# A change to a kernel

A Trainium2 kernel in raw Bass. Each change is traced through the code before it is run; then its result is given, and at the end why.

## The inputs

From the reference program:

~~~python
D_MODEL = 1024
BATCH = 1
SEQ = 512
DEPTH = 1
GRID_W = 64
N_MEM = 256
D_HYENA = 512
HYENA_GROUPS = 8
HYENA_ORDER = 2
SHORT_CONV = 3
FILTER_BANDS = 16
FILTER_EMB = 1 + 2 * FILTER_BANDS
FILTER_FF = 64
DECAY_TARGET = 1e-2
FAST_DECAY_PCT = 0.3
SLOW_DECAY_PCT = 1.5
N_Q_HEADS = 8
N_KV_HEADS = 2
HEAD_DIM = 64
D_ATTN = N_Q_HEADS * HEAD_DIM
D_KV = N_KV_HEADS * HEAD_DIM
Q_BLOCK = 128
ROPE_THETA = 10000.0
D_MIX = D_HYENA + D_ATTN
D_IN = (HYENA_ORDER + 1) * D_HYENA + D_ATTN + 2 * D_KV
MEM_HEADS = 4
MEM_HEAD_DIM = 128
D_MEM_ATTN = MEM_HEADS * MEM_HEAD_DIM
N_GROUPS = 4
EXPERTS_PER_GROUP = 4
N_EXPERTS = N_GROUPS * EXPERTS_PER_GROUP
TOP_K = 2
D_EXPERT = 512
EPS = 1e-6
kernel_name = 'hybrid_hyena_gqa_hmoe_encoder'
~~~

The reference program's inputs, by name, type and shape:

~~~text
x: float32 [1, 512, 1024]
mem: float32 [1, 256, 1024]
norm_mix: float32 [1, 1024]
w_in: float32 [1, 1024, 2304]
hyena_short_w: float32 [1, 3, 1536]
hyena_short_b: float32 [1, 1536]
filt_w1: float32 [1, 33, 64]
filt_b1: float32 [1, 64]
filt_w2: float32 [1, 64, 64]
filt_b2: float32 [1, 64]
filt_w3: float32 [1, 64, 2048]
filt_sin_freq: float32 [1, 2, 64]
hyena_skip: float32 [1, 2, 512]
attn_q_norm: float32 [1, 64]
attn_k_norm: float32 [1, 64]
out_norm_hyena: float32 [1, 512]
out_norm_attn: float32 [1, 512]
w_out: float32 [1, 1024, 1024]
norm_xattn: float32 [1, 1024]
norm_mem: float32 [1, 1024]
w_q_mem: float32 [1, 1024, 512]
w_k_mem: float32 [1, 1024, 512]
w_v_mem: float32 [1, 1024, 512]
mem_q_norm: float32 [1, 128]
mem_k_norm: float32 [1, 128]
w_o_mem: float32 [1, 512, 1024]
norm_moe: float32 [1, 1024]
w_router_grp: float32 [1, 1024, 4]
b_router_grp: float32 [1, 4]
w_router_exp: float32 [1, 1024, 16]
b_router_exp: float32 [1, 16]
w_gate: float32 [1, 16, 1024, 512]
w_up: float32 [1, 16, 1024, 512]
w_down: float32 [1, 16, 512, 1024]
~~~

## The kernel

This version passes the check below. Parts that the changes do not touch are left out, as marked.

~~~python
from contextlib import ExitStack
import numpy as np
import concourse.bass as bass
from concourse import mybir
F32 = mybir.dt.float32
F32R = mybir.dt.float32r
I32 = mybir.dt.int32
ALU = mybir.AluOpType
ACT = mybir.ActivationFunctionType
AX = mybir.AxisListType
P = 128
T, D = 512, 1024
TT, KT = T // P, D // P
# ... lines 14 to 17 left out
HALF = T // 2
NQ, NKV, HD = 8, 2, 64
MH, MHD = 4, 128
NG, EPG = 4, 4
NE = NG * EPG
FE = 512
FB, FF = 33, 64
EPS = 1e-6
NB = 28
MAXB = 24
SPARE = 2 * T
# ... lines 29 to 34 stand in the diff
COLS = {}
_at = 0
for _name, _n in (("norm_mix", KT), ("norm_xattn", KT), ("norm_mem", KT), ("norm_moe", KT),
                  ("short_w", 3 * 12), ("short_b", 12), ("skip", 2 * CT), ("hyena_norm", CT),
# ... lines 39 to 42 left out
ROWS = {}
_at = 0
for _name, _n in (("gq", HD), ("gk", HD), ("gmq", MHD), ("gmk", MHD), ("b_router", NG + NE),
                  ("first4", 4), ("expert", NE), ("extra", 8)):
# ... lines 47 to 90 left out
def build(nc, a, out, rec_dram, xn_dram, y_dram):
    with ExitStack() as ctx:
        base = nc.sbuf_base + (-nc.sbuf_base) % 64
        used = []
        def at(name, kb, shape, dt=F32):
            return nc.alloc_sbuf_tensor_at(name, shape, dt, offset=base + int(kb * KB))
# ... lines 97 to 119 left out
        dft = at("dft", 104, [P, 2, 4, HALF])
        idft = at("idft", 112, [P, 2, 4, HALF])
# ... lines 122 to 141 left out
        x2 = at("x2", 120, [P, TT, D])
        yT_hi = at("yT_hi", 136, [P, KT, T], F32R)
        yT_lo = at("yT_lo", 64, [P, KT, T], F32R)
# ... lines 145 to 150 left out
        xn = at("xn", 80, [P, TT, D])
        mq = at("mq", 152, [P, TT, 512])
        mqT = at("mqT", 160, [P, MH, T])
        mpT = at("mpT", 176, [P, MH, MT, T])
# ... lines 155 to 166 stand in the diff
        meta_i = at("meta_i", 185, [P, 2, 2], I32)
        meta_g = at("meta_g", 185.125, [P, 2, 1])
        gather_i = at("gather_i", 185.25, [P, 2, 1], I32)
        e_tab = at("e_tab", 185.5, [1, 32], I32)
        slot_i = at("slot_i", 186, [P, 2, TT], I32)
        wr = at("wr", 187, [P, KT, NG + NE])
        rec = at("rec", 188, [P, 2, TT, 4])
# ... lines 174 to 176 left out
        ident = at("ident", 201, [P, P])
        ones = at("ones", 201.5, [P, P])
        blk = at("blk", 202, [P, P])
        tri = at("tri", 202.5, [P, P])
        small = at("small", 203, [P, 400])
        banks = [ctx.enter_context(nc.psum_tensor(f"bank{b}", [P, 512], F32)) for b in range(8)]
        def sem(name):
            return ctx.enter_context(nc.semaphore(name))
        jobs = psum_jobs()
        number, place, uses = {}, {}, [0] * 8
        turn, first_s = 0, jobs.index(("S", 0))
        last_s = max(n for n, j in enumerate(jobs) if j[0] == "PT")
        for n, j in enumerate(jobs):
            if j[0] == "O":
                b = 6 + j[1] % 2
            else:
                number[j] = len(number)
                span = 6 if first_s <= n <= last_s else 8
                b, turn = turn % span, (turn + 1) % span
# ... lines 196 to 199 left out
        def bank(job):
            return banks[place[job][0]]
        def wait_filled(eng, job):
            eng.wait_ge(filled, number[job] + 1)
        def free(ins, job):
            ins.then_inc(freed[place[job][0]], 1)
        def wait_freed(eng, job):
            eng.wait_ge(freed[place[job][0]], place[job][1] + 1)
        def open_bank(pe, job):
            b, use = place[job]
# ... lines 210 to 216 stand in the diff
        ring_used = sem("ring_used")
        s_hi = sem("hi_ready")
        s_xn = sem("xn_ready")
        s_arg = sem("mlp_arg_ready")
# ... lines 221 to 256 left out
        s_r4 = sem("route_expert_exp")
        s_oh = sem("onehots_ready")
        s_slot = sem("slots_ready")
        s_scat = sem("records_scattered")
# ... lines 261 to 279 stand in the diff
        def row(name):
            lo, hi = ROWS[name]
            return rows[:, lo:hi]
        w_in = a["w_in"][0].rearrange("(t p) n -> p t n", p=P)
# ... lines 284 to 303 left out
        def wait_used(eng, n):
# ... lines 305 to 307 left out
            else:
                eng.wait_ge(ring_used, sum(last_piece[p[0]] != m for m, p in enumerate(pieces[:n + 1])))
# ... lines 310 to 320 left out
        def _(sp_):
# ... lines 322 to 325 left out
            sp_.dma_start(cols[:], a["cols"]).then_inc(ld["cols"], 16)
            sp_.dma_start(zemb[:], a["zemb"]).then_inc(ld["zemb"], 16)
            sp_.dma_start(w1[:], a["filt_w1"][0]).then_inc(ld["w12"], 16)
            sp_.dma_start(w2[:], a["filt_w2"][0]).then_inc(ld["w12"], 16)
            x_src = a["x"][0].rearrange("(i p) d -> p i d", p=P)
            for n, m in enumerate((ident, ones, blk, tri)):
                sp_.dma_start(m[:], a["mats"][:, n, :]).then_inc(ld["mats"], 16)
            sp_.dma_start(mem_raw[:], a["mem"][0].rearrange("(j p) d -> p j d", p=P)).then_inc(ld["mem"], 16)
            for n in range(NSLOT):
                load_piece(n)
            for i in range(TT):
                sp_.dma_start(x_in[:, i, :], x_src[:, i, :]).then_inc(ld["x"], 16)
            sp_.dma_start(w3[:], a["filt_w3"][0]).then_inc(ld["w3"], 16)
            sp_.dma_start(decay[:], a["decay"]).then_inc(ld["decay"], 16)
            sp_.dma_start(dft[:], a["dft"]).then_inc(ld["dft"], 16)
            sp_.dma_start(rows[:], a["rows"]).then_inc(ld["rows"], 16)
            sp_.dma_start(rope[:], a["rope"]).then_inc(ld["rope"], 16)
            sp_.dma_start(idft[:], a["idft"]).then_inc(ld["idft"], 16)
            sp_.dma_start(rec_dram, a["rec_init"]).then_inc(ld["rec0"], 16)
            for n in range(NSLOT, len(pieces)):
                load_piece(n)
                if n == last_piece["kv"] + NSLOT:
                    wait_freed(sp_, ("inv", 1, CT - 1))
                    sp_.wait_ge(s_z, 2 * CT)
                    for i in range(TT):
                        sp_.dma_start(x2[:, i, :], x_src[:, i, :]).then_inc(ld["x2"], 16)
            views = [wg_v, wu_v, wd_v]
            def slot_view(s):
                return slot[s][:].rearrange("p (t n) -> p t n", t=(8, 8, 4)[s % 3])
            wait_freed(sp_, ("mk", MT - 1))
            wait_freed(sp_, ("mv", MT - 1))
# ... lines 357 to 362 stand in the diff
            sp_.wait_ge(s_store, 16 * TT)
            for s in range(3, 6):
                sp_.dma_start(slot_view(s), views[s - 3][:, 1]).then_inc(w_ld[s], 16)
            sp_.wait_ge(s_scat, 16 * 2 * TT)
# ... lines 367 to 382 stand in the diff
            for i in range(TT):
                for r in range(2):
                    sp_.dma_start(y_back[:, r, i, :], y_dram[r * T + i * P:r * T + (i + 1) * P, :])\
                        .then_inc(ld["back"], 16)
            for i in range(TT):
                sp_.wait_ge(s_fin, 2 * (i + 1))
                sp_.dma_start(out[0, i * P:(i + 1) * P, :], x2[:, i, :]).then_inc(s_out, 16)
            sp_.wait_ge(s_out, 16 * TT)
        @block.gpsimd
        def _(pool):
            steps = [0]
            def link(ins):
                steps[0] += 1
                ins.then_inc(pchain, 1)
                pool.wait_ge(pchain, steps[0])
            def filter_parts(o, t):
# ... lines 399 to 402 left out
                pool.tensor_tensor(sum_diff[o][:, 1, t, :], fwd, bwd, ALU.subtract).then_inc(s_spdm, 1)
            def spec_parts(o, f):
                pool.wait_ge(s_ke, 2 * o + f + 1)
                for c in range(2):
                    pool.tensor_tensor(spec[:, o, f, c, :], ep[:, c, :], ep[:, 2 + c, :], ALU.add)
                    last = pool.tensor_tensor(spec[:, o, f, 2 + c, :], ep[:, c, :], ep[:, 2 + c, :], ALU.subtract)
                last.then_inc(s_kab, 1)
# ... lines 410 to 433 left out
            for i in range(TT):
                pool.wait_ge(s_xn, TT + 3 + i + 1)
                pool.dma_start(xn_dram[i * P:(i + 1) * P, :], xn[:, i, :]).then_inc(s_store, 16)
            pool.wait_ge(ld["rec0"], 16)
            pool.wait_ge(s_slot, 1)
            for r in range(2):
                for i in range(TT):
                    pool.indirect_dma_start(rec_dram, bass.IndirectOffsetOnAxis(ap=slot_i[:, r, i:i + 1], axis=0),
                                            rec[:, r, i, :], None).then_inc(s_scat, 16)
            pool.wait_ge(ld["rec"], 16)
            pool.wait_ge(s_store, 16 * TT)
            pool.wait_ge(s_tab, 1)
# ... lines 446 to 452 stand in the diff
                    .then_inc(s_meta, 1)
            def gather(b, q):
                if not isinstance(b, int) or b >= 2:
                    pool.wait_ge(s_t, 2 * b - 2)
                pool.tensor_copy(gather_i[:, q, :], rec_sb[:, bass.ds(b, 1), 0:1].rearrange("p b c -> p (b c)"))\
                    .then_inc(s_gi, 1)
                pool.wait_ge(s_gi, b + 1)
                pool.sem_inc(waited_pool, 1)
                pool.indirect_dma_start(hg[q][:], None, xn_dram,
# ... lines 462 to 468 stand in the diff
                pool.sem_inc(waited_pool, 1)
                pool.indirect_dma_start(y_dram, bass.IndirectOffsetOnAxis(ap=meta_i[:, q, 0:1], axis=0),
                                        eo[q][:], None).then_inc(s_sc[q], 16)
            gather(0, 0)
# ... lines 473 to 478 left out
            nb = pool.value_load(e_tab[0:1, 31:32], min_val=0, max_val=MAXB - NE) + NE
            with pool.Fori(2, nb, 2) as b:
# ... lines 481 to 487 left out
            for q in range(2):
                pool.wait_ge(s_gath[q], (nb + 2) * 8)
        @block.scalar
        def _(act):
            steps = [0]
            def link(ins):
                steps[0] += 1
                ins.then_inc(achain, 1)
                act.wait_ge(achain, steps[0])
            def sine(j, dst):
                act.wait_ge(s_arg, j + 1)
                act.activation(dst[:], mlp_arg[:], ACT.Sin).then_inc(s_sin, 1)
            fb_flat = at("junk", 192, [P, D])[:]
            eps = small[:, 395:396]
            def rms(src, first, n, count):
                for i in range(n):
                    act.activation(fb_flat, src[:, i, :], ACT.Square, accum_out=small[:, first + i:first + i + 1])\
                        .then_inc(s_sq, 1)
                    act.wait_ge(s_sq, count - n + i + 1)
                act.activation(small[:, 16 + first:16 + first + n], small[:, first:first + n], ACT.Sqrt,
                               bias=eps, scale=1.0 / D).then_inc(s_rms, 1)
            act.wait_ge(ld["cols"], 16)
# ... lines 510 to 516 left out
            def head_rms(first, n, width, count):
                act.wait_ge(s_ms, count)
                act.activation(small[:, first:first + n], small[:, first:first + n], ACT.Sqrt, bias=eps,
                               scale=1.0 / width).then_inc(s_hrms, 1)
            def weight_hi(lo, n):
                for m in range(lo, lo + n):
# ... lines 523 to 525 left out
                    act.activation(w_hi[m % NSLOT][:], w_raw[m % NSLOT][:], ACT.Copy).then_inc(s_wh, 1)
            def split_hi(job, dst, scale=1.0):
                wait_filled(act, job)
                act.activation(dst, bank(job)[:], ACT.Copy, scale=scale).then_inc(s_hi, 1)
            def centre_tap(lo):
                for c in range(lo, lo + 4):
                    job = ("u", c)
                    wait_filled(act, job)
                    act.activation(u[:, c, :].rearrange("p (two m) -> p two m", two=2),
                                   bank(job)[:].rearrange("p (m two) -> p two m", two=2), ACT.Identity,
                                   bias=col("short_b", c), scale=col("short_w", 12 + c)).then_inc(s_conv, 1)
# ... lines 537 to 571 left out
            act.wait_ge(ld["x"], 16 * TT)
            rms(x_in, 4, TT, TT)
            act.wait_ge(ld["mem"], 16)
# ... lines 575 to 579 left out
            act.wait_ge(s_xn, TT + 1)
# ... lines 581 to 601 left out
            act.wait_ge(ld["rows"], 16)
            act.activation(row("gq"), row("gq"), ACT.Copy, scale=HD ** -0.5).then_inc(s_gq, 1)
# ... lines 604 to 652 left out
            def gqa_exp(s):
# ... lines 654 to 657 left out
                free(act.activation(pr[:, s % NPR, :], bank(("S", s))[:], ACT.Exp, bias=small[:, 100 + s:101 + s],
                                    scale=small[:, c0:c0 + 1],
# ... lines 660 to 677 left out
            def x_norm_squares(first, jobkey, count):
                for i in range(TT):
# ... lines 680 to 683 left out
                    act.wait_ge(s_sq, count + i + 1)
                    act.activation(small[:, 16 + first + i:17 + first + i], small[:, first + i:first + i + 1], ACT.Sqrt,
                                   bias=eps, scale=1.0 / D).then_inc(s_rms, 1)
# ... lines 687 to 691 left out
            act.wait_ge(s_xn, TT + 2)
# ... lines 693 to 699 left out
            def mem_exp(s):
# ... lines 701 to 704 left out
                for c in range(2):
                    ins = act.activation(pr[:, s % NPR, c * NM:(c + 1) * NM], bank(("MS", s))[:, c * NM:(c + 1) * NM], ACT.Exp,
                                         bias=small[:, 180 + 2 * s + c:181 + 2 * s + c],
                                         scale=small[:, 40 + MH * i + 2 * hp + c:41 + MH * i + 2 * hp + c],
                                         accum_out=small[:, 200 + 2 * s + c:201 + 2 * s + c])
                free(ins, ("MS", s))
            def mem_pt(s):
# ... lines 712 to 714 left out
                free(act.activation(mpT[:, 2 * hp:2 * hp + 2, :, i * P:(i + 1) * P],
                                    bank(job)[:].rearrange("p (h t n) -> p h t n", h=2, t=MT), ACT.Copy), job)
# ... lines 717 to 725 left out
            for k in range(0, KT, 2):
                wait_filled(act, ("hT", 2, k))
                free(act.activation(hT[:, k, :], bank(("hT", 2, k))[:], ACT.Copy, scale=col("norm_moe", k)), ("hT", 2, k))
            x_norm_squares(12, "wom", 10)
            act.wait_ge(s_r1, 1)
# ... lines 731 to 777 stand in the diff
            def link(ins):
                steps[0] += 1
                ins.then_inc(dchain, 1)
                dve.wait_ge(dchain, steps[0])
            def range_reduce(j):
# ... lines 783 to 786 left out
                link(dve.tensor_scalar(mlp_arg[:], bank(job)[0:FF, :], col("b1" if j == 0 else "b2", 0, FF),
                                       col("freq", j, FF), ALU.add, ALU.mult))
                link(dve.tensor_scalar(mlp_k[:], mlp_arg[:], 1.0 / (2 * np.pi), 12582912.0, ALU.mult, ALU.add))
                link(dve.tensor_scalar(mlp_k[:], mlp_k[:], 12582912.0, None, ALU.subtract))
                hi = 6.28125
                link(dve.scalar_tensor_tensor(mlp_arg[:], mlp_k[:], -hi, mlp_arg[:], ALU.mult, ALU.add))
                link(dve.scalar_tensor_tensor(mlp_arg[:], mlp_k[:], -(2 * np.pi - hi), mlp_arg[:], ALU.mult, ALU.add))
                dve.tensor_scalar(mlp_arg[:], mlp_arg[:], float(np.float32(-3.1415925)), float(np.float32(3.1415925)),
                                  ALU.max, ALU.min).then_inc(s_arg, 1)
            dve.wait_ge(ld["cols"], 16)
            def weight_lo(lo, n):
                for m in range(lo, lo + n):
                    dve.wait_ge(s_wh, m + 1)
                    slot_ = m % NSLOT
# ... lines 801 to 820 left out
            for i in range(TT):
                dve.tensor_scalar(x_in[:, i, :], x_in[:, i, :], small[:, 20 + i:21 + i], None, ALU.mult).then_inc(s_xn, 1)
            dve.wait_ge(s_rms, 2)
            dve.reciprocal(small[:, 16:18], small[:, 16:18]).then_inc(s_xn, 1)
# ... lines 825 to 830 left out
            dve.wait_ge(ld["decay"], 16)
            def filters(o, t):
# ... lines 833 to 836 left out
                if o == 0 and t == 1:
                    dve.wait_ge(s_hi, KT // 2)
# ... lines 839 to 923 left out
            def pointwise(o, f):
# ... lines 925 to 932 left out
                dve.tensor_tensor(ab[:, 3, :], ep[:, 1, :], ep[:, 3, :], ALU.subtract).then_inc(s_b, 1)
# ... lines 934 to 950 left out
                dve.tensor_tensor(s_[:, 3, :], ep[:, 2, :], ab[:, 1, :], ALU.subtract).then_inc(s_ab, 1)
# ... lines 952 to 987 left out
            dve.wait_ge(ld["rows"], 16)
            dve.wait_ge(ld["rope"], 16)
# ... lines 990 to 1047 left out
            def hyena_norm(c):
# ... lines 1049 to 1052 left out
                def pairs(ap):
# ... lines 1054 to 1104 left out
            dve.wait_ge(ld["x2"], 16 * TT)
# ... lines 1106 to 1115 left out
            dve.reciprocal(small[:, 24:28], small[:, 24:28]).then_inc(s_xn, 1)
# ... lines 1117 to 1155 left out
            for k in range(1, KT, 2):
                job = ("hT", 2, k)
                wait_filled(dve, job)
                free(dve.tensor_scalar(hT[:, k, :], bank(job)[:], col("norm_moe", k), None, ALU.mult), job)
            def R(lo, n):
                return rt[:, lo:lo + n]
            def R3(lo, w, n=TT):
                return rt[:, lo:lo + n * w].rearrange("p (t w) -> p t w", w=w)
            def bc(x, w):
                return x.unsqueeze(2).to_broadcast([P, TT, w])
# ... lines 1166 to 1173 stand in the diff
            for i in range(TT):
                ins = dve.scalar_tensor_tensor(lg[:, i, :], bank(job)[:, i * 20:(i + 1) * 20], small[:, 28 + i:29 + i],
                                               row("b_router"), ALU.mult, ALU.add)
            free(ins, job)
            wait_freed(dve, job)
            gl = lg[:, :, 0:NG]
            link(dve.tensor_reduce(R(80, 4), gl, AX.X, ALU.max))
            dve.tensor_tensor(R3(84, 4), gl, bc(R(80, 4), 4), ALU.subtract).then_inc(s_r1, 1)
            first4 = row("first4").unsqueeze(1).to_broadcast([P, TT, 4])
            def first_only(dst, x, top, scratch, scratch1):
                link(dve.tensor_tensor(dst, x, bc(top, 4), ALU.is_equal))
                link(dve.tensor_tensor(scratch, dst, first4, ALU.mult))
                link(dve.tensor_reduce(scratch1, scratch, AX.X, ALU.max))
                link(dve.tensor_tensor(dst, scratch, bc(scratch1, 4), ALU.is_equal))
            ohg = R3(120, 4)
            first_only(ohg, gl, R(80, 4), R3(136, 4), R(152, 4))
# ... lines 1190 to 1202 left out
            dve.tensor_tensor(R(200, 4), R(180, 4), R(176, 4), ALU.subtract).then_inc(s_r3, 1)
            first_only(oh2, rest, R(180, 4), R3(136, 4), R(152, 4))
            dve.wait_ge(s_r2, 1)
            link(dve.tensor_reduce(R(260, 4), R3(100, 4), AX.X, ALU.add))
            link(dve.reciprocal(R(260, 4), R(260, 4)))
            dve.wait_ge(s_r4, 1)
            link(dve.tensor_scalar(R(264, 4), R(204, 4), 1.0, None, ALU.add))
            link(dve.reciprocal(R(264, 4), R(264, 4)))
            link(dve.tensor_tensor(R(268, 4), R(260, 4), R(264, 4), ALU.mult))
            link(dve.tensor_tensor(R(272, 4), R(268, 4), R(204, 4), ALU.mult))
            E1 = rt[:, 300:364].rearrange("p (t g e) -> p t g e", t=TT, g=NG)
            E2 = rt[:, 364:428].rearrange("p (t g e) -> p t g e", t=TT, g=NG)
            for oh, E in ((oh1, E1), (oh2, E2)):
                for t in range(TT):
                    ins = dve.tensor_tensor(E[:, t], ohg[:, t, :].unsqueeze(2).to_broadcast([P, NG, EPG]),
                                            oh[:, t, :].unsqueeze(1).to_broadcast([P, NG, EPG]), ALU.mult)
            link(ins)
# ... lines 1220 to 1228 stand in the diff
                    link(dve.scalar_tensor_tensor(dst, x, float(v), dst, op, ALU.add))
            ov, inc, nxt = R(720, 16), R(736, 16), R(752, 16)
            above(ov, cnt, (128, 256, 384), ALU.is_gt, None)
            link(dve.tensor_copy(inc, ov))
            for s in (1, 2, 4, 8):
                dve.tensor_copy(nxt[:, 0:s], inc[:, 0:s])
                link(dve.tensor_tensor(nxt[:, s:], inc[:, s:], inc[:, 0:NE - s], ALU.add))
                inc, nxt = nxt, inc
            hi = R(780, 64)
            above(hi, pos, (128, 256, 384), ALU.is_ge, None)
            far, lo, blkn = R(850, 64), R(920, 64), R(990, 64)
            link(dve.scalar_tensor_tensor(lo, hi, -128.0, pos, ALU.mult, ALU.add))
            link(dve.tensor_scalar(far, hi, 0.0, None, ALU.is_gt))
            exp4 = row("expert").unsqueeze(1).to_broadcast([P, TT, NE])
            link(dve.tensor_tensor(R(1060, 16), inc, ov, ALU.subtract))
            link(dve.tensor_tensor(R(1060, 16), R(1060, 16), row("expert"), ALU.subtract))
# ... lines 1245 to 1256 left out
            for r in range(2):
                dve.tensor_copy(rec[:, r, :, 0], tok)
                dve.tensor_scalar(rec[:, r, :, 1], tok, float(r * T), None, ALU.add)
                dve.tensor_copy(rec[:, r, :, 3], tok)
                ins = dve.tensor_copy(rec[:, r, :, 2], R(268 + 4 * r, 4))
            ins.then_inc(s_slot, 1)
            tab = rt[0:1, 1300:1332]
            tot = inc[0:1, 15:16]
            cmp = rt[0:1, 1340:1468].rearrange("p (i e) -> p i e", e=NE)
            link(dve.tensor_tensor(cmp, inc[0:1, :].unsqueeze(1).to_broadcast([1, 8, NE]),
                                   rows[0:1, ROWS["extra"][0]:ROWS["extra"][1]].unsqueeze(2).to_broadcast([1, 8, NE]), ALU.is_le))
            link(dve.memset(tab, 0.0))
            dve.tensor_copy(tab[:, 0:NE], rows[0:1, ROWS["expert"][0]:ROWS["expert"][1]])
            link(dve.tensor_reduce(tab[:, NE:NE + 8], cmp, AX.X, ALU.add))
            link(dve.tensor_scalar(tab[:, NE:NE + 8], tab[:, NE:NE + 8], float(NE - 1), None, ALU.min))
            half = rt[0:1, 1480:1481]
# ... lines 1273 to 1311 stand in the diff
                dve.wait_ge(s_fin, 2 * i + 1)
                dve.tensor_tensor(x2[:, i, :], x2[:, i, :], y_back[:, 1, i, :], ALU.add).then_inc(s_fin, 1)
        @block.tensor
        def _(pe):
            def done(ins):
                ins.then_inc(filled, 1)
            def accumulate(job, dst, pairs):
                for n, (l, r) in enumerate(pairs):
                    ins = pe.matmul(dst, l, r, start=(n == 0), stop=(n == len(pairs) - 1))
                return ins
            def transposes(job, srcs, width=P):
                open_bank(pe, job)
                for n, s in enumerate(srcs):
                    ins = pe.transpose(bank(job)[:, n * width:(n + 1) * width], s, ident[:])
                done(ins)
            def mlp(j):
                job = ("mlp", j)
                open_bank(pe, job)
                if j == 0:
                    pe.wait_ge(ld["w12"], 32)
                    pe.wait_ge(ld["zemb"], 16)
# ... lines 1333 to 1340 left out
            def residual_done(key):
                def ready(k):
                    if k % (KT // 2) == 0:
                        for i in range(TT):
                            wait_freed(pe, (key, 2 * k // KT, i))
                return ready
            def chunk_jobs(name, act_hi, act_lo, weights_first=False, width=512, part=slice(None)):
                for n in range(first_piece[name], last_piece[name] + 1)[part]:
# ... lines 1349 to 1351 left out
                    for j, job in enumerate(jobs_):
                        if k0 == 0:
                            open_bank(pe, job)
                        tile_ = slice(j * P, (j + 1) * P)
# ... lines 1356 to 1400 left out
            pe.wait_ge(ld["mats"], 64)
            pe.wait_ge(ld["mem"], 16)
# ... lines 1403 to 1408 left out
            hT_jobs(0, x_in, lambda k: pe.wait_ge(s_xn, TT))
            pe.wait_ge(s_sin, 2)
            pe.wait_ge(ld["w3"], 16)
# ... lines 1412 to 1414 left out
            pe.wait_ge(ld["dft"], 16)
# ... lines 1416 to 1438 left out
            def inv_jobs(o):
                pe.wait_ge(s_ab, 2 * o + 2)
                if o == 0:
                    pe.wait_ge(ld["idft"], 16)
# ... lines 1443 to 1472 left out
            def score(s):
# ... lines 1474 to 1481 left out
                lo = HD * (h % 2)
# ... lines 1483 to 1548 left out
            for h in range(MH):
                job = ("mo", h)
                open_bank(pe, job)
                done(accumulate(job, bank(job)[:], [(mv[:, k, h * MHD:(h + 1) * MHD], mpT[:, h, k, :]) for k in range(MT)]))
# ... lines 1553 to 1556 left out
            hT_jobs(2, x2, residual_done("wom"))
            for k in range(KT):
# ... lines 1559 to 1561 left out
            pe.wait_ge(ld["wr"], 16)
            for i in range(TT):
                ins = accumulate(job, bank(job)[:, i * 20:(i + 1) * 20],
                                 [(hT[:, k, i * P:(i + 1) * P], wr[:, k, :]) for k in range(KT)])
            done(ins)
# ... lines 1567 to 1638 stand in the diff
    freq = (half + 0.5) * 2.0 * np.pi / (2 * T)
    parity = np.concatenate([t[0::2], t[1::2]])
    ang = parity[:, None] * freq[None, :]
    cs, sn = np.cos(ang), -np.sin(ang)
    dft = np.zeros((P, 2, 4, HALF))
    for par in range(2):
        for k in range(2):
            r = par * HALF + k * P
            dft[:, k, 2 * par] = cs[r:r + P]
            dft[:, k, 2 * par + 1] = sn[r:r + P]
    idft = np.zeros((P, 2, 4, HALF))
    for f in range(2):
        for par in range(2):
            r = slice(par * HALF, (par + 1) * HALF)
            idft[:, f, 2 * par] = cs[r, f * P:(f + 1) * P].T / T
# ... lines 1654 to 1666 left out
        for s, pos in enumerate((tok // 64, tok % 64)):
# ... lines 1668 to 1677 left out
    rec = np.zeros((P, NB, 4))
# ... lines 1679 to 1681 left out
_DIRECT = ["x", "mem", "w_in", "filt_w1", "filt_w2", "filt_w3", "w_out", "w_q_mem", "w_k_mem", "w_v_mem", "w_o_mem",
           "w_gate", "w_up", "w_down"]
def kernel(**inputs):
# ... lines 1685 to 1687 left out
    arrays = {k: v[k] for k in _DIRECT}
    arrays.update(_constants())
# ... lines 1690 to 1694 left out
    not_first = np.ones((P, 1), np.float32)
    not_first[0] = 0.0
    token = (np.arange(P)[:, None] + P * np.arange(TT)[None, :]).astype(np.float32)
    arrays["cols"] = np.ascontiguousarray(np.concatenate(
        [column(v[k]) for k in ("norm_mix", "norm_xattn", "norm_mem", "norm_moe", "hyena_short_w", "hyena_short_b",
                                "hyena_skip", "out_norm_hyena", "out_norm_attn", "filt_b1", "filt_b2")]
        + [column(v["filt_sin_freq"][0, j]) for j in range(2)]
        + [column(v["mem_q_norm"]), not_first, token], axis=1))
    one_row = np.concatenate([v["attn_q_norm"][0], v["attn_k_norm"][0], v["mem_q_norm"][0], v["mem_k_norm"][0],
# ... lines 1704 to 1709 stand in the diff
    nc = _bacc.Bacc("TRN2", target_bir_lowering=False, num_devices=1)
    aps = {k: nc.dram_tensor(f"in_{k}", x.shape, mybir.dt.from_np(x.dtype), kind="ExternalInput").ap()
           for k, x in arrays.items()}
    out = nc.dram_tensor("out_0_dram", (1, T, D), F32, kind="ExternalOutput").ap()
    rec_dram = nc.dram_tensor("rec_dram", (P * NB, 4), F32, kind="Internal").ap()
    xn_dram = nc.dram_tensor("xn_dram", (T, D), F32, kind="Internal").ap()
    y_dram = nc.dram_tensor("y_dram", (2 * T + P, D), F32, kind="Internal").ap()
    build(nc, aps, out, rec_dram, xn_dram, y_dram)
    r = _run(nc, [{f"in_{k}": x for k, x in arrays.items()}], core_ids=[0])
    return r.results[0]["out_0_dram"]
~~~

## The check

Each version is built for the chip and then run in the instruction-level simulator with its race detector on. The run must end, and the outputs must be finite and agree with the reference within bounds. A version can fail by a data race, a semaphore race, a deadlock, NaN or inf, wrong values, a read of memory that it has not written, or a refusal by the build. The simulator fills memory that was never written with NaN and refuses most reads of bytes that still belong to an earlier tile.

## Change 1, to the kernel above

~~~diff
--- before.py
+++ after.py
@@ -29,6 +29,8 @@
 AHEAD = 4
 MAHEAD = 3
 HN_STEP = 6
+NHI = 6
+PIECES = 12
 NSLOT = 3
 NPR = 4
 KB = 1024
@@ -155,12 +157,17 @@
         moT_hi = at("moT_hi", 104, [P, MH, T], F32R)
         moT_lo = at("moT_lo", 112, [P, MH, T], F32R)
         slot = [at(f"slot{s}", 16 * s, [P, 4096]) for s in range(6)]
+        e_hi = [at(f"e_hi{j}", 96 + 4 * j, [P, 1024], F32R) for j in range(NHI)]
+        e_lo = [at(f"e_lo{s}", 16 * s, [P, 4096], F32R) for s in range(6)]
         hg = [at(f"hg{q}", 136 + 4 * q, [P, D]) for q in range(2)]
-        hgT = [at(f"hgT{q}", 144 + 4 * q, [P, KT, P]) for q in range(2)]
-        sg = [at(f"sg{q}", 152 + 2 * q, [P, FE]) for q in range(2)]
-        ga = [at(f"ga{q}", 156 + 2 * q, [P, FE]) for q in range(2)]
-        gaT = [at(f"gaT{q}", 160 + 2 * q, [P, 4, P]) for q in range(2)]
-        eo = [at(f"eo{q}", 164 + 4 * q, [P, D]) for q in range(2)]
+        hgT_hi = at("hgT_hi", 144, [P, KT * P], F32R)
+        hgT_lo = at("hgT_lo", 148, [P, KT * P], F32R)
+        sg = at("sg", 152, [P, FE])
+        ga = at("ga", 154, [P, FE])
+        gaT_hi = at("gaT_hi", 156, [P, FE], F32R)
+        gaT_lo = at("gaT_lo", 158, [P, FE], F32R)
+        eo = [at(f"eo{q}", 160 + 4 * q, [P, D]) for q in range(2)]
+        g_moe = at("g_moe", 168, [P, D])
         y_back = at("y_back", 0, [P, 2, TT, D])
         rt = at("rt", 172, [P, 3072])
         rec_sb = at("rec_sb", 184, [P, NB, 4])
@@ -210,7 +217,7 @@
             if use:
                 pe.wait_ge(freed[b], use)
         ld = {k: sem(f"ld_{k}") for k in ("x", "mem", "cols", "rows", "rope", "mats", "w12", "w3", "zemb", "decay",
-                                          "dft", "idft", "x2", "wr", "rec0", "rec", "back")}
+                                          "dft", "idft", "x2", "g_moe", "wr", "rec0", "rec", "back")}
         ring_ld = [sem(f"ring_ld{s}") for s in range(NSLOT)]
         s_wh = sem("weight_hi_ready")
         s_wl = sem("weight_lo_ready")
@@ -261,19 +268,26 @@
         s_tab = sem("tables_ready")
         dchain, achain, pchain = sem("dve_step"), sem("act_step"), sem("pool_step")
         w_ld = [sem(f"expert_w_ld{s}") for s in range(6)]
-        s_gate, s_up, s_down0, s_down = sem("gate_done"), sem("up_done"), sem("down0_done"), sem("down_done")
+        s_ehi = sem("expert_hi_ready")
+        s_elo = sem("expert_lo_ready")
+        s_used = sem("expert_piece_used")
         s_gath = [sem(f"gathered{q}") for q in range(2)]
         s_gi = sem("gather_index_ready")
         s_t = sem("rows_transposed")
-        s_ta, s_td = sem("rowsT_evac_act"), sem("rowsT_evac_dve")
+        s_rhi, s_rlo = sem("rowsT_hi_ready"), sem("rowsT_lo_ready")
         s_silu, s_mul = sem("silu_done"), sem("act_mul_done")
-        s_at, s_ate = sem("actT_filled"), sem("actT_evac")
-        s_oa, s_od = sem("out_evac_act"), sem("out_evac_dve")
+        s_at = sem("actT_filled")
+        s_ahi, s_alo = sem("actT_hi_ready"), sem("actT_lo_ready")
+        s_oa = sem("out_evac")
         s_meta = sem("meta_ready")
         s_sc = [sem(f"rows_scattered{q}") for q in range(2)]
         s_fin = sem("sum_ready")
         s_out = sem("stored")
         waited_pool, waited_sp = sem("waited_pool"), sem("waited_sp")
+        def count(b, j):
+            return j + 1 if isinstance(b, int) and b == 0 else PIECES * b + j - 3
+        def buffer(b, j):
+            return (j if isinstance(b, int) and b == 0 else j + 8) % NHI
         def col(name, i=0, n=P):
             c = COLS[name] + i
             return cols[0:n, c:c + 1]
@@ -357,6 +371,7 @@
             wait_freed(sp_, ("mo", MH - 1))
             wait_used(sp_, len(pieces) - 1)
             sp_.dma_start(wr[:], a["w_router"]).then_inc(ld["wr"], 16)
+            sp_.dma_start(g_moe[:], a["g_moe"]).then_inc(ld["g_moe"], 16)
             for s in range(3):
                 sp_.dma_start(slot_view(s), views[s][:, 0]).then_inc(w_ld[s], 16)
             wait_freed(sp_, ("router",))
@@ -367,16 +382,22 @@
             sp_.dma_start(rec_sb[:], rec_dram.rearrange("(p b) c -> p b c", p=P)).then_inc(ld["rec"], 16)
             sp_.wait_ge(s_tab, 1)
             nb = sp_.value_load(e_tab[0:1, 31:32], min_val=0, max_val=MAXB - NE) + NE
-            with sp_.Fori(2, nb, 2) as b:
+            def expert_load(b, q, c):
+                e = sp_.value_load(e_tab[0:1, bass.ds(b, 1)], min_val=0, max_val=NE - 1)
+                sp_.wait_ge(s_used, (count(b - 2, 3), count(b - 2, 7), count(b - 1, 11))[c])
+                sp_.sem_inc(waited_sp, 1)
+                s = 3 * q + c
+                sp_.dma_start(slot_view(s), views[c][:, bass.ds(e, 1)].rearrange("p e t n -> p (e t) n"))\
+                    .then_inc(w_ld[s], 16)
+            for b, q, c in ((2, 0, 0), (2, 0, 1), (3, 1, 0), (3, 1, 1), (2, 0, 2)):
+                expert_load(b, q, c)
+            with sp_.Fori(4, nb, 2) as b:
                 for q in range(2):
-                    e = sp_.value_load(e_tab[0:1, bass.ds(b + q, 1)], min_val=0, max_val=NE - 1)
-                    for c, used_by in enumerate((s_gate, s_up, s_down)):
-                        sp_.wait_ge(used_by, b + q - 1)
-                        sp_.sem_inc(waited_sp, 1)
-                        s = 3 * q + c
-                        sp_.dma_start(slot_view(s), views[c][:, bass.ds(e, 1)].rearrange("p e t n -> p (e t) n"))\
-                            .then_inc(w_ld[s], 16)
-            sp_.wait_ge(s_down, nb)
+                    expert_load(b + q, q, 0)
+                    expert_load(b + q, q, 1)
+                    expert_load(b + q - 1, 1 - q, 2)
+            expert_load(nb - 1, 1, 2)
+            sp_.wait_ge(s_used, count(nb, 3))
             sp_.sem_inc(waited_sp, 1)
             for q in range(2):
                 sp_.wait_ge(s_sc[q], nb * 8)
@@ -446,7 +467,6 @@
             def meta(b, q):
                 if not isinstance(b, int) or b >= 2:
                     pool.wait_ge(s_oa, b - 1)
-                    pool.wait_ge(s_od, b - 1)
                     pool.wait_ge(s_sc[q], (b - q) * 8)
                 pool.tensor_copy(meta_i[:, q, 0:1], rec_sb[:, bass.ds(b, 1), 1:2].rearrange("p b c -> p (b c)"))
                 pool.tensor_copy(meta_g[:, q, :], rec_sb[:, bass.ds(b, 1), 2:3].rearrange("p b c -> p (b c)"))\
@@ -462,7 +482,6 @@
                                         bass.IndirectOffsetOnAxis(ap=gather_i[:, q, :], axis=0)).then_inc(s_gath[q], 16)
             def scatter(b, q):
                 pool.wait_ge(s_oa, b + 1)
-                pool.wait_ge(s_od, b + 1)
                 pool.wait_ge(s_meta, b + 1)
                 if not isinstance(b, int) or b >= 1:
                     pool.wait_ge(s_sc[1 - q], (b + q) * 8)
@@ -731,47 +750,60 @@
             act.activation(rt[:, 100:116], rt[:, 84:100], ACT.Exp).then_inc(s_r2, 1)
             act.wait_ge(s_r3, 1)
             act.activation(rt[:, 204:208], rt[:, 200:204], ACT.Exp).then_inc(s_r4, 1)
-            def rows_evac(b, q):
-                act.wait_ge(s_t, 2 * b + 1)
+            def hi_part(b, slot_, part, j):
+                if not isinstance(b, int) or count(b, j) > NHI:
+                    act.wait_ge(s_used, count(b, j) - NHI)
+                act.activation(e_hi[buffer(b, j)][:], slot[slot_][:, 1024 * part:1024 * (part + 1)], ACT.Copy).then_inc(s_ehi, 1)
+            def hi_parts(b, q, lo, hi):
+                for j in range(lo, hi):
+                    kind, part = j // 4, j % 4
+                    slot_ = 3 * q + kind if kind < 2 else 3 * (1 - q) + 2
+                    act.wait_ge(w_ld[slot_], (b - q) * 8 + 16 if kind < 2 else (b + q) * 8)
+                    hi_part(b, slot_, part, j)
+            def rows_hi(b):
+                act.wait_ge(s_t, 2 * b + 2)
+                for half in range(2):
+                    ins = act.activation(hgT_hi[:, 512 * half:512 * (half + 1)], banks[half][:], ACT.Copy)
+                ins.then_inc(s_rhi, 1)
+            def silu(b):
+                act.wait_ge(s_used, count(b, 3))
+                if not isinstance(b, int) or b >= 1:
+                    act.wait_ge(s_mul, b)
+                act.activation(sg[:], banks[2][:], ACT.Silu).then_inc(s_silu, 1)
+            def actT_hi(b):
+                act.wait_ge(s_at, b + 1)
+                act.activation(gaT_hi[:], banks[4][:], ACT.Copy).then_inc(s_ahi, 1)
+            def out_evac(b, q, used):
+                act.wait_ge(s_used, used)
+                act.wait_ge(s_meta, b + 1)
+                act.activation(eo[q][:, 0:512], banks[5][:], ACT.Copy, scale=meta_g[:, q, :])
+                act.activation(eo[q][:, 512:D], banks[6][:], ACT.Copy, scale=meta_g[:, q, :]).then_inc(s_oa, 1)
+            def turn(b, q):
+                hi_parts(b, q, 0, 4)
                 if not isinstance(b, int) or b >= 2:
-                    act.wait_ge(s_up, b - 1)
-                for k in range(4):
-                    ins = act.activation(hgT[q][:, k, :], banks[0][:, k * P:(k + 1) * P], ACT.Copy, scale=col("norm_moe", k))
-                ins.then_inc(s_ta, 1)
-            def silu(b, q):
-                act.wait_ge(s_gate, b + 1)
-                if not isinstance(b, int) or b >= 2:
-                    act.wait_ge(s_mul, b - 1)
-                act.activation(sg[q][:], banks[2][:], ACT.Silu).then_inc(s_silu, 1)
-            def actT_evac(b, q):
-                act.wait_ge(s_at, b + 1)
-                if not isinstance(b, int) or b >= 2:
-                    act.wait_ge(s_down, b - 1)
-                act.activation(gaT[q][:].rearrange("p k n -> p (k n)"), banks[4][:], ACT.Copy).then_inc(s_ate, 1)
-            def out_evac(b, q):
-                act.wait_ge(s_down0, b + 1)
-                act.wait_ge(s_meta, b + 1)
-                act.activation(eo[q][:, 0:512], banks[5][:], ACT.Copy, scale=meta_g[:, q, :]).then_inc(s_oa, 1)
-            rows_evac(0, 0)
-            silu(0, 0)
-            rows_evac(1, 1)
-            actT_evac(0, 0)
-            silu(1, 1)
-            rows_evac(2, 0)
-            out_evac(0, 0)
-            actT_evac(1, 1)
+                    out_evac(b - 2, q, count(b - 1, 11))
+                if not isinstance(b, int) or b >= 1:
+                    actT_hi(b - 1)
+                first = isinstance(b, int) and b == 0
+                hi_parts(b, q, 4, 8 if first else 9)
+                silu(b)
+                if not first:
+                    hi_parts(b, q, 9, PIECES)
+                rows_hi(b + 1)
+            rows_hi(0)
+            turn(0, 0)
+            turn(1, 1)
             act.wait_ge(s_tab, 1)
             nb = act.value_load(e_tab[0:1, 31:32], min_val=0, max_val=MAXB - NE) + NE
             with act.Fori(2, nb, 2) as b:
-                silu(b, 0)
-                rows_evac(b + 1, 1)
-                out_evac(b - 1, 1)
-                actT_evac(b, 0)
-                silu(b + 1, 1)
-                rows_evac(b + 2, 0)
-                out_evac(b, 0)
-                actT_evac(b + 1, 1)
-            out_evac(nb - 1, 1)
+                turn(b, 0)
+                turn(b + 1, 1)
+            out_evac(nb - 2, 0, count(nb - 1, 11))
+            actT_hi(nb - 1)
+            act.wait_ge(w_ld[5], nb * 8)
+            for j in range(4):
+                hi_part(nb, 5, j, j)
+            out_evac(nb - 1, 1, count(nb, 3))
         @block.vector
         def _(dve):
             steps = [0]
@@ -1166,8 +1198,10 @@
             dve.wait_ge(s_rms, 2 + 2 * TT)
             dve.reciprocal(small[:, 28:32], small[:, 28:32]).then_inc(s_xn, 1)
             dve.wait_ge(s_xn, TT + 3)
+            dve.wait_ge(ld["g_moe"], 16)
             for i in range(TT):
-                dve.tensor_scalar(xn[:, i, :], x2[:, i, :], small[:, 28 + i:29 + i], None, ALU.mult).then_inc(s_xn, 1)
+                dve.scalar_tensor_tensor(xn[:, i, :], x2[:, i, :], small[:, 28 + i:29 + i], g_moe[:], ALU.mult, ALU.mult)\
+                    .then_inc(s_xn, 1)
             lg = R3(0, NG + NE)
             job = ("router",)
             wait_filled(dve, job)
@@ -1220,9 +1254,17 @@
             dve.tensor_tensor(R(428, 64), R(300, 64), R(364, 64), ALU.add).then_inc(s_oh, 1)
             job = ("count",)
             wait_filled(dve, job)
-            free(dve.tensor_copy(R(500, 80), bank(job)[:, 0:80]), job)
+            free(dve.tensor_copy(rt[:, 1500:1628], bank(job)[:, 0:128]), job)
             wait_freed(dve, job)
-            pos, cnt = R(500, 64), R(564, 16)
+            within, whole = rt[:, 1500:1564], rt[:, 1564:1628]
+            ends = R(516, 64)
+            link(dve.tensor_copy(ends[:, 0:NE], whole[:, 0:NE]))
+            for i in range(1, TT):
+                link(dve.tensor_tensor(ends[:, NE * i:NE * (i + 1)], ends[:, NE * (i - 1):NE * i],
+                                       whole[:, NE * i:NE * (i + 1)], ALU.add))
+            pos, cnt = R(1640, 64), R(564, 16)
+            dve.tensor_copy(pos[:, 0:NE], within[:, 0:NE])
+            link(dve.tensor_tensor(pos[:, NE:], within[:, NE:], ends[:, 0:3 * NE], ALU.add))
             def above(dst, x, bounds, op, scratch):
                 link(dve.tensor_scalar(dst, x, float(bounds[0]), None, op))
                 for v in bounds[1:]:
@@ -1273,39 +1315,51 @@
             above(half, tot, (1, 3, 5, 7), ALU.is_ge, None)
             link(dve.tensor_scalar(tab[:, 31:32], half, 2.0, None, ALU.mult))
             dve.tensor_copy(e_tab[:], tab).then_inc(s_tab, 1)
-            def rows_evac(b, q):
-                dve.wait_ge(s_t, 2 * b + 2)
-                if not isinstance(b, int) or b >= 2:
-                    dve.wait_ge(s_up, b - 1)
-                for k in range(4, 8):
-                    ins = dve.tensor_scalar(hgT[q][:, k, :], banks[1][:, (k - 4) * P:(k - 3) * P], col("norm_moe", k), None, ALU.mult)
-                ins.then_inc(s_td, 1)
-            def act_mul(b, q):
+            def lo_part(b, slot_, part, j):
+                dve.wait_ge(s_ehi, count(b, j))
+                at_ = slice(1024 * part, 1024 * (part + 1))
+                dve.tensor_tensor(e_lo[slot_][:, at_], slot[slot_][:, at_], e_hi[buffer(b, j)][:].bitcast(F32), ALU.subtract)\
+                    .then_inc(s_elo, 1)
+            def lo_parts(b, q, lo, hi):
+                for j in range(lo, hi):
+                    kind = j // 4
+                    lo_part(b, 3 * q + kind if kind < 2 else 3 * (1 - q) + 2, j % 4, j)
+            def rows_lo(b):
+                dve.wait_ge(s_rhi, b + 1)
+                for half in range(2):
+                    at_ = slice(512 * half, 512 * (half + 1))
+                    ins = dve.tensor_tensor(hgT_lo[:, at_], banks[half][:], hgT_hi[:, at_].bitcast(F32), ALU.subtract)
+                ins.then_inc(s_rlo, 1)
+            def act_mul(b):
                 dve.wait_ge(s_silu, b + 1)
-                dve.wait_ge(s_up, b + 1)
-                if not isinstance(b, int) or b >= 2:
-                    dve.wait_ge(s_at, b - 1)
-                dve.tensor_tensor(ga[q][:], sg[q][:], banks[3][:], ALU.mult).then_inc(s_mul, 1)
-            def out_evac(b, q):
-                dve.wait_ge(s_down, b + 1)
-                dve.wait_ge(s_meta, b + 1)
-                dve.tensor_scalar(eo[q][:, 512:D], banks[6][:], meta_g[:, q, :], None, ALU.mult).then_inc(s_od, 1)
+                dve.wait_ge(s_used, count(b, 7))
+                if not isinstance(b, int) or b >= 1:
+                    dve.wait_ge(s_at, b)
+                dve.tensor_tensor(ga[:], sg[:], banks[3][:], ALU.mult).then_inc(s_mul, 1)
+            def actT_lo(b):
+                dve.wait_ge(s_ahi, b + 1)
+                dve.tensor_tensor(gaT_lo[:], banks[4][:], gaT_hi[:].bitcast(F32), ALU.subtract).then_inc(s_alo, 1)
+            def turn(b, q):
+                lo_parts(b, q, 0, 4)
+                if not isinstance(b, int) or b >= 1:
+                    actT_lo(b - 1)
+                if isinstance(b, int) and b == 0:
+                    lo_parts(b, q, 4, 8)
+                else:
+                    lo_parts(b, q, 4, PIECES)
+                act_mul(b)
+                rows_lo(b + 1)
             dve.wait_ge(s_tab, 1)
-            rows_evac(0, 0)
-            act_mul(0, 0)
-            rows_evac(1, 1)
-            act_mul(1, 1)
-            rows_evac(2, 0)
-            out_evac(0, 0)
+            rows_lo(0)
+            turn(0, 0)
+            turn(1, 1)
             nb = dve.value_load(e_tab[0:1, 31:32], min_val=0, max_val=MAXB - NE) + NE
             with dve.Fori(2, nb, 2) as b:
-                act_mul(b, 0)
-                rows_evac(b + 1, 1)
-                out_evac(b - 1, 1)
-                act_mul(b + 1, 1)
-                rows_evac(b + 2, 0)
-                out_evac(b, 0)
-            out_evac(nb - 1, 1)
+                turn(b, 0)
+                turn(b + 1, 1)
+            actT_lo(nb - 1)
+            for j in range(4):
+                lo_part(nb, 5, j, j)
             dve.wait_ge(ld["back"], 16 * 2 * TT)
             for i in range(TT):
                 dve.tensor_tensor(x2[:, i, :], x2[:, i, :], y_back[:, 0, i, :], ALU.add).then_inc(s_fin, 1)
@@ -1567,72 +1621,72 @@
             job = ("count",)
             open_bank(pe, job)
             pe.wait_ge(s_oh, 1)
-            for i in range(TT + 1):
-                pairs = [(ones[:], rt[:, 428 + NE * j:428 + NE * (j + 1)]) for j in range(i)]
-                if i < TT:
-                    pairs += [(tri[:], rt[:, 428 + NE * i:428 + NE * (i + 1)])]
-                ins = accumulate(job, bank(job)[:, i * NE:(i + 1) * NE], pairs)
-            done(ins)
+            pe.matmul(bank(job)[:, 0:64], tri[:], rt[:, 428:492], start=True, stop=True)
+            done(pe.matmul(bank(job)[:, 64:128], ones[:], rt[:, 428:492], start=True, stop=True))
             for b in range(7):
                 pe.wait_ge(freed[b], uses[b])
             pe.wait_ge(s_tab, 1)
-            def view(s):
-                return slot[s][:].rearrange("p (t n) -> p t n", t=(8, 8, 4)[s % 3])
             def rows_T(b, q):
                 pe.wait_ge(s_gath[q], (b - q) * 8 + 16)
                 if not isinstance(b, int) or b >= 1:
-                    pe.wait_ge(s_ta, b)
-                    pe.wait_ge(s_td, b)
+                    pe.wait_ge(s_rlo, b)
                 for half in range(2):
                     for k in range(4):
                         c = 4 * half + k
                         ins = pe.transpose(banks[half][:, k * P:(k + 1) * P], hg[q][:, c * P:(c + 1) * P], ident[:])
                     ins.then_inc(s_t, 1)
+            def three(dst, act_hi, act_lo, w_hi_, w_lo_, first, last):
+                pe.matmul(dst, act_hi, w_hi_, start=first, stop=False)
+                pe.matmul(dst, act_hi, w_lo_, start=False, stop=False)
+                return pe.matmul(dst, act_lo, w_hi_, start=False, stop=last)
             def gate_up(b, q):
-                pe.wait_ge(s_ta, b + 1)
-                pe.wait_ge(s_td, b + 1)
+                pe.wait_ge(s_rlo, b + 1)
                 if not isinstance(b, int) or b >= 1:
                     pe.wait_ge(s_mul, b)
-                for c, sem_ in ((0, s_gate), (1, s_up)):
-                    pe.wait_ge(w_ld[3 * q + c], (b - q) * 8 + 16)
-                    w = view(3 * q + c)
-                    accumulate(None, banks[2 + c][:], [(hgT[q][:, k, :], w[:, k, :]) for k in range(KT)]).then_inc(sem_, 1)
-            def acts_T(b, q):
+                for j in range(8):
+                    kind, part = j // 4, j % 4
+                    pe.wait_ge(s_elo, count(b, j))
+                    for kk in range(2):
+                        k = 2 * part + kk
+                        tile_, cols_ = slice(k * P, (k + 1) * P), slice(kk * 512, (kk + 1) * 512)
+                        lo_ = slice(k * 512, (k + 1) * 512)
+                        ins = three(banks[2 + kind][:], hgT_hi[:, tile_], hgT_lo[:, tile_], e_hi[buffer(b, j)][:, cols_],
+                                    e_lo[3 * q + kind][:, lo_], k == 0, k == KT - 1)
+                    ins.then_inc(s_used, 1)
+            def acts_T(b):
                 pe.wait_ge(s_mul, b + 1)
                 if not isinstance(b, int) or b >= 1:
-                    pe.wait_ge(s_ate, b)
+                    pe.wait_ge(s_alo, b)
                 for k in range(4):
-                    ins = pe.transpose(banks[4][:, k * P:(k + 1) * P], ga[q][:, k * P:(k + 1) * P], ident[:])
+                    ins = pe.transpose(banks[4][:, k * P:(k + 1) * P], ga[:, k * P:(k + 1) * P], ident[:])
                 ins.then_inc(s_at, 1)
-            def down(b, q):
-                pe.wait_ge(s_ate, b + 1)
-                pe.wait_ge(w_ld[3 * q + 2], (b - q) * 8 + 16)
+            def down(b, q, turn_, j0):
+                pe.wait_ge(s_alo, b + 1)
                 if not isinstance(b, int) or b >= 1:
                     pe.wait_ge(s_oa, b)
-                    pe.wait_ge(s_od, b)
-                w = view(3 * q + 2)
-                for half, sem_ in ((0, s_down0), (1, s_down)):
-                    accumulate(None, banks[5 + half][:], [(gaT[q][:, k, :], w[:, k, half * 512:(half + 1) * 512])
-                                                          for k in range(4)]).then_inc(sem_, 1)
+                for k in range(4):
+                    pe.wait_ge(s_elo, count(turn_, j0 + k))
+                    tile_ = slice(k * P, (k + 1) * P)
+                    for half in range(2):
+                        cols_ = slice(half * 512, (half + 1) * 512)
+                        lo_ = slice(k * D + half * 512, k * D + (half + 1) * 512)
+                        ins = three(banks[5 + half][:], gaT_hi[:, tile_], gaT_lo[:, tile_], e_hi[buffer(turn_, j0 + k)][:, cols_],
+                                    e_lo[3 * q + 2][:, lo_], k == 0, k == 3)
+                    ins.then_inc(s_used, 1)
+            def turn(b, q):
+                gate_up(b, q)
+                rows_T(b + 1, 1 - q)
+                if not isinstance(b, int) or b >= 1:
+                    down(b - 1, 1 - q, b, 8)
+                acts_T(b)
             rows_T(0, 0)
-            gate_up(0, 0)
-            rows_T(1, 1)
-            acts_T(0, 0)
-            gate_up(1, 1)
-            rows_T(2, 0)
-            down(0, 0)
-            acts_T(1, 1)
+            turn(0, 0)
+            turn(1, 1)
             nb = pe.value_load(e_tab[0:1, 31:32], min_val=0, max_val=MAXB - NE) + NE
             with pe.Fori(2, nb, 2) as b:
-                gate_up(b, 0)
-                rows_T(b + 1, 1)
-                down(b - 1, 1)
-                acts_T(b, 0)
-                gate_up(b + 1, 1)
-                rows_T(b + 2, 0)
-                down(b, 0)
-                acts_T(b + 1, 1)
-            down(nb - 1, 1)
+                turn(b, 0)
+                turn(b + 1, 1)
+            down(nb - 1, 1, nb, 0)
 def _constants():
     t = np.arange(T)
     half = np.arange(HALF)
@@ -1704,6 +1758,7 @@
                               v["b_router_grp"][0], v["b_router_exp"][0],
                               np.array([4, 3, 2, 1], np.float32), np.arange(NE, dtype=np.float32),
                               np.arange(8, dtype=np.float32)])
+    arrays["g_moe"] = np.ascontiguousarray(np.broadcast_to(v["norm_moe"][0], (P, D)))
     arrays["rows"] = np.ascontiguousarray(np.broadcast_to(one_row, (P, one_row.size)))
     arrays["w_router"] = np.ascontiguousarray(
         np.concatenate([v["w_router_grp"][0], v["w_router_exp"][0]], axis=1).reshape(KT, P, NG + NE).transpose(1, 0, 2))
~~~

### Trace

1. The diff, in order.
   - Constants `NHI`=6 and `PIECES`=12.
   - SBUF: `e_hi` (six 4 KiB buffers), `e_lo` over the weight slots, split `hgT`/`gaT`, single `sg`/`ga`, moved `eo`, new `g_moe`.
   - Semaphores: `ld["g_moe"]` and new expert semaphores, plus helpers `count` and `buffer`.
   - SP: `g_moe` load, reordered expert loads, `s_used` waits.
   - Pool: the `s_od` waits go.
   - ACT, DVE and PE: expert loop in hi/lo pieces over banks 0 to 6.
   - DVE: `xn` multiplied by `g_moe`; the count table is summed on DVE in `rt`. PE: two count matmuls.
   - Host: `arrays["g_moe"]`.

2. Map in KiB. `e_hi` 96–120, `x2` 120–136, `hg` 136–144, `hgT_hi` 144–148, `hgT_lo` 148–152, `sg` 152–154, `ga` 154–156, `gaT` 156–160, `eo` 160–168, `g_moe` 168–172, `rt` 172–184, `rec_sb` from 184. Nothing live in the expert phase overlaps, apart from the intended in-place `e_lo` on `slot` (0–96). `e_hi` covers `moT_hi`/`moT_lo`; ACT writes it only after `rows_hi(0)` waits `s_t` ≥ 2. PE raises that after `freed[b]` for seven banks and `s_tab`, so the older matmuls are over.

3. Can the `g_moe` load hit a live tensor at 168–172? `mqT` ends at 168 and `mpT` starts at 176. The load follows the waits for `mo` and the last ring piece. Some allocations are left out, `hT` among them, so the printed lines show no conflict but cannot exclude one.

4. Is `g_moe` written before it is read? The DMA increments `ld["g_moe"]` by 16 and DVE waits for 16. Its host shape is (128, 1024), its tile `[P, D]`. Scaling `xn` by the norm weight before the gather replaces the removed `col("norm_moe", k)` scales on `hgT`. One factor moved, none doubled.

5. Count. `within` = tri·onehot at 1500–1563, `whole` = ones·onehot at 1564–1627. `ends` occupies 516–579, so `cnt = R(564,16)` is exactly `ends[:,48:64]`, the total. `pos` for tile 1 is within₁ + whole₀; for tile 3 within₃ + whole₀+whole₁+whole₂. This equals the old chain. The second `start=True` in the same bank clears bits but not data, and neither group accumulates afterwards. `pos` at 1640–1703 misses `cmp` (to 1468) and `half` (1480). Each dependent sum is behind a `link`. Closed.

6. Numbering. Block 0: `count(0,j)` = 1..8. Turn 1: 12+j−3 = 9..20. Turn 2: 21..32. `buffer` must be (count−1) mod 6: for b ≥ 1, 12b+j−4 ≡ j+2 ≡ j+8. They agree on both sides of the int/loop boundary.

7. Weight semaphores. Gate at b=2, q=0 waits 32, the second load of slot 0. Down of block b−1 waits `(b+q)*8`: b=1 gives 16 on slot 2, b=2 gives 16 on slot 5, b=3 gives 32 on slot 2. The end, `w_ld[5]` ≥ 8nb, is block nb−1. SP waits run 4, 8, 12, 16, 20, then 24, 28, 32, 36, 40, 44. Each is the PE's last use of the slot being refilled, so two DMAs never share a slot's semaphore in flight.

8. Can ACT overwrite an `e_hi` that is still read? `hi_part` waits `s_used` ≥ count−6, the previous occupant's last matmul. PE had waited `s_elo`, so DVE's read precedes it too. Block 0, j=6 waits 1. The in-place `e_lo` write follows `s_ehi`, which follows ACT's read of that piece.

9. Single `hgT`: `rows_hi(b+1)` waits `s_t` ≥ 2b+4, not `count(b,7)`. Could up pieces still read it? PE issues `gate_up(b)` before `rows_T(b+1)`, and the Trainium skill's TensorE page states that matmuls start and complete in program order, so the transpose's increment closes it. `gaT_hi` gets the same cover: `acts_T(b)` follows `down(b-1)`. `rows_lo` and `actT_lo` follow `s_rhi` and `s_ahi`, so ACT and DVE do not share a bank at once.

10. Banks. 0/1: `rows_T(b)` waits `s_rlo` ≥ b. 2/3: `s_mul` ≥ b, with silu before it. 4: `s_alo` ≥ b. 5/6: `s_oa` ≥ b, incremented on the second, bank 6 evacuation of in-order ACT, which justifies dropping `s_od`. `sg` is guarded by `s_mul` ≥ b, `ga` by `s_at` ≥ b. `eo[q]` is guarded through `s_meta`, since `meta(b)` waits the scatter of b−2; `meta_g` through `s_oa` ≥ b−1.

11. Deadlock, turn 0: ACT pieces 6 and 7 in zero-based order need `s_used` 1 and 2, which PE gives once DVE subtracts pieces 0 and 1. Turn 1: ACT pieces 13..17 need used 7..11, silu needs 12, pieces 18..20 need 12..14. PE's gate pieces 9..12 need only `s_elo` 9..12, `s_rlo` 2 and `s_mul` 1, which `acts_T(0)` has already waited for. DVE then passes `lo_parts(4,12)`; PE finishes 16, runs `rows_T(2)`, `down(0)` to used 20, and `acts_T(1)` after `act_mul(1)`. Nothing circles.

12. Turn 2: ACT's pieces 21..24 need used 15..18, then `out_evac(0)` needs 20; all come from turn 1. Down of block 2 is loaded at used ≥ 20 and needed in turn 3. Does Pool's order still fit, its lines being partly left out? The old ACT also took `rows_evac(b+2)` before `out_evac(b)`, and the old PE `rows_T(b+1)` before `down(b-1)`; the new order demands the same gathers before the same scatters.

13. Last trip: turn(nb−1) transposes block nb, as before. Then `out_evac(nb-2)`, `actT_hi(nb-1)`, four pieces from slot 5, `down(nb-1,1,nb,0)` and `out_evac(nb-1)` match in all three engines. SP waits 12nb before `y_back` is loaded over slots 0 and 1.

14. Operands. Gate layout: k·512 with part = k//2, kk = k%2. Down: k·1024 plus half·512. Both operands of `three` are F32R, each output fills one bank, and `start` is set only on the first product at k=0. The DVE subtractions have at most one PSUM input. Hi·hi + hi·lo + lo·hi drops only the lo·lo product. The semaphore total is unchanged: nine removed, nine added.

15. Forecast: no fault appears in the printed lines. The riskiest new access is `rows_hi(b+1)` overwriting the single `hgT_hi`, closed by `act.wait_ge(s_t, 2 * b + 2)` with in-order matmul completion. What remains is the hidden occupant of 168–172 and the builder's registers for the larger SP loop. A pass is expected.

Verdict before the run: it passes the check (chance of passing: 82 in 100).

### Result

The version passed the check.

## Why change 1 passed

A near version failed with a semaphore race:

~~~text
SemaphoreRace: DVE (I-3095) increments semaphore 187:expert_lo_ready from 8 to 12 and is not ordered after PE (I-5528)'s wait for it >= 3, which can be met by DVE (I-3084) (incremented it to 3) and also by this update: on hardware the wait may pass after either.
~~~

From that version to this one (the hunks that bear on the fault; 8 others are left out):

~~~diff
--- before.py
+++ after.py
@@ -285,4 +285,8 @@
         s_out = sem("stored")
         waited_pool, waited_sp = sem("waited_pool"), sem("waited_sp")
+        def count(b, j):
+            return j + 1 if isinstance(b, int) and b == 0 else PIECES * b + j - 3
+        def buffer(b, j):
+            return (j if isinstance(b, int) and b == 0 else j + 8) % NHI
         def col(name, i=0, n=P):
             c = COLS[name] + i
@@ -784,7 +788,5 @@
                 hi_parts(b, q, 4, 8 if first else 9)
                 silu(b)
-                if first:
-                    act.sem_inc(s_ehi, 4)
-                else:
+                if not first:
                     hi_parts(b, q, 9, PIECES)
                 rows_hi(b + 1)
@@ -1344,5 +1346,4 @@
                 if isinstance(b, int) and b == 0:
                     lo_parts(b, q, 4, 8)
-                    dve.sem_inc(s_elo, 4)
                 else:
                     lo_parts(b, q, 4, PIECES)
@@ -1645,10 +1646,10 @@
                 for j in range(8):
                     kind, part = j // 4, j % 4
-                    pe.wait_ge(s_elo, PIECES * b + j + 1)
+                    pe.wait_ge(s_elo, count(b, j))
                     for kk in range(2):
                         k = 2 * part + kk
                         tile_, cols_ = slice(k * P, (k + 1) * P), slice(kk * 512, (kk + 1) * 512)
                         lo_ = slice(k * 512, (k + 1) * 512)
-                        ins = three(banks[2 + kind][:], hgT_hi[:, tile_], hgT_lo[:, tile_], e_hi[j % NHI][:, cols_],
+                        ins = three(banks[2 + kind][:], hgT_hi[:, tile_], hgT_lo[:, tile_], e_hi[buffer(b, j)][:, cols_],
                                     e_lo[3 * q + kind][:, lo_], k == 0, k == KT - 1)
                     ins.then_inc(s_used, 1)
@@ -1665,10 +1666,10 @@
                     pe.wait_ge(s_oa, b)
                 for k in range(4):
-                    pe.wait_ge(s_elo, PIECES * turn_ + j0 + k + 1)
+                    pe.wait_ge(s_elo, count(turn_, j0 + k))
                     tile_ = slice(k * P, (k + 1) * P)
                     for half in range(2):
                         cols_ = slice(half * 512, (half + 1) * 512)
                         lo_ = slice(k * D + half * 512, k * D + (half + 1) * 512)
-                        ins = three(banks[5 + half][:], gaT_hi[:, tile_], gaT_lo[:, tile_], e_hi[(j0 + k) % NHI][:, cols_],
+                        ins = three(banks[5 + half][:], gaT_hi[:, tile_], gaT_lo[:, tile_], e_hi[buffer(turn_, j0 + k)][:, cols_],
                                     e_lo[3 * q + 2][:, lo_], k == 0, k == 3)
                     ins.then_inc(s_used, 1)
@@ -1676,7 +1677,5 @@
                 gate_up(b, q)
                 rows_T(b + 1, 1 - q)
-                if isinstance(b, int) and b == 0:
-                    pe.sem_inc(s_used, 4)
-                else:
+                if not isinstance(b, int) or b >= 1:
                     down(b - 1, 1 - q, b, 8)
                 acts_T(b)
~~~

The easiest place to break is the numbering of `s_elo`, `s_ehi` and `s_used`. Block 0 has eight pieces and every later turn has twelve. The near version counted twelve for every turn and filled the gap with `dve.sem_inc(s_elo, 4)`.

The message names that padding. I-3095 takes `expert_lo_ready` from 8 to 12, unordered after PE's wait for 3, which I-3084 should meet. The Trainium skill's PSUM page gives the rule: a sequencer-only instruction waits for earlier ones to be dispatched, not completed. The padding could therefore land while the subtractions were unfinished. Two completions plus 4 would pass the wait for 3, and PE could use an `e_lo` piece not yet written.

In the passing version `count(b, j)` closes the gap by arithmetic: block 0 gives 1 to 8, turn 1 gives 9 to 20, turn 2 gives 21 to 32, and the epilogue ends at `12nb`. Each increment of `s_elo` is attached to the subtraction in `lo_part`. Those of `s_ehi` and `s_used` ride the ACT copy and the last matmul of a piece. `buffer` keeps the six-buffer rotation aligned with that numbering.

The near version also padded `s_ehi` and `s_used` with `sem_inc`. The message does not name them, and those races were not run separately.

The trace in hindsight. The forecast was right. Step 6 decided the arithmetic: 1 to 8, 9 to 20, 21 to 32, then `12nb`, with matching buffers. Steps 7, 8 and 11 carry it into waits and recount correctly. The gap is that no step asks whether every increment of `s_elo`, `s_ehi` and `s_used` is attached to the instruction that finishes the piece, which is what the near version violated. Step 3 rested on left-out allocations and step 12 on partly left-out Pool code. The pass shows no failure from the occupant of 168 to 172, from Pool's order or from the builder's registers for the SP loop, under this checker; the chip was not run.

To carry over. When a first trip produces fewer pieces than the steady loop, check that the wait values skip the missing ones by arithmetic, and that each increment rides the producing engine instruction rather than a trailing `sem_inc` that is ordered neither after the wait nor after the increments the wait counts.
